# A change to a kernel

A Trainium2 kernel in raw Bass. Each change is traced through the code before it is run; then its result is given, and at the end why.

## The inputs

From the reference program:

~~~python
D_MODEL = 1024
BATCH = 1
SEQ = 1024
DEPTH = 2
N_MIXERS = 2
PLE_DIM = 256
EPS = 1e-6
NEG_BIG = -1e30
A_HEADS = 16
A_KV_HEADS = 4
A_GROUP = A_HEADS // A_KV_HEADS
A_HEAD_DIM = D_MODEL // A_HEADS
A_WIDTH = A_HEADS * A_HEAD_DIM
A_KV_WIDTH = A_KV_HEADS * A_HEAD_DIM
A_IN = A_WIDTH + 2 * A_KV_WIDTH + A_WIDTH
WINDOW = 128
BLOCK = 128
B_HEADS = 16
B_NOPE = 64
B_ROPE = 32
B_VDIM = 64
B_WIDTH = B_HEADS * B_VDIM
Q_LORA = 384
KV_LORA = 256
B_IN = Q_LORA + KV_LORA + B_ROPE + B_WIDTH
ROPE_THETA = 10000.0
Q_BLOCK = 128
N_A = (DEPTH + 1) // 2
N_B = DEPTH // 2
DEPTH_2 = 1
SSM_HEADDIM = 64
SSM_HEADS = 16
SSM_INNER = SSM_HEADS * SSM_HEADDIM
SSM_GROUPS = 2
SSM_HPG = SSM_HEADS // SSM_GROUPS
SSM_STATE = 64
CONV_K = 4
CHUNK = 128
CONV_DIM = SSM_INNER + 2 * SSM_GROUPS * SSM_STATE
ATT_HEADS = 8
ATT_HEADDIM = 128
ATT_INNER = ATT_HEADS * ATT_HEADDIM
N_BRANCHES = 2
IN_COLS = int(sum(IN_SPLITS))
_drawn_inputs = setup_inputs
def setup_inputs(seed=0):
    out = dict(first_inputs(seed))
    for name, value in second_inputs(seed + 1).items():
        if name != "x":
            out[name + "_2"] = value
    return out
def setup_inputs(seed=0):
    import zlib
    import numpy as np
    out = dict(_drawn_inputs(seed))
    spreads = {}
    factors = {'norm_g': 4.57,
     'a_sink': 45.376,
     'b_q_norm': 8.0,
     'b_kv_norm': 8.0,
     'ple_norm_g': 4.572,
     'b_ada_2': 7.773,
     'norm_w_2': 4.378,
     'conv_b_2': 25.476,
     'd_skip_2': 38.096,
     'ssm_norm_w_2': 6.324,
     'b_gate_2': 31.485}
    for name, (base, spread) in spreads.items():
        noise = np.random.default_rng([zlib.crc32(name.encode()), seed]).standard_normal(out[name].shape)
        drawn = base * np.exp(spread * noise) if base else spread * noise
        out[name] = __import__('jax').numpy.asarray(drawn.astype(out[name].dtype))
    for name, factor in factors.items():
        out[name] = (out[name] * factor).astype(out[name].dtype)
    return out
~~~

## The kernel

This version passes the check below. Parts that the changes do not touch are left out, as marked.

~~~python
from contextlib import ExitStack
import concourse.bass as bass
from concourse import mybir
F32 = mybir.dt.float32
F32R = mybir.dt.float32r
ALU = mybir.AluOpType
ACT = mybir.ActivationFunctionType
AX = mybir.AxisListType.X
P = 128
T = 1024
H = 512
EPS = 1e-6
NEG = -1e30
A_HD, A_KV, A_GRP = 64, 4, 4
B_HEADS = 16
B_SCALE = 96.0 ** -0.5
C_SCALE = 128.0 ** -0.5
Z_SSM, XBC, DT, Q_ATT, K_ATT, V_ATT, Z_ATT, F_ATT, G_LOG = 0, 1024, 2304, 2320, 3344, 4368, 5392, 6416, 6424
STOP = None
def weight_plan():
    pl = []
    def add(name, arr, j, K, *cols):
        pl.append((name, arr, j, K, cols))
    def full(name, arr, j, K, c0, n):
# ... lines 25 to 39 stand in the diff
    add("brope", "b_w_in", 0, 1024, (None, 64), (640, 672), (656, 672), (640, 656))
    full("bz", "b_w_in", 0, 1024, 672, 8)
# ... lines 42 to 56 left out
    W = "w_in_2"
    add("dtf", W, None, 1024, (DT, DT + 16), (F_ATT, F_ATT + 8))
    full("xbc", W, None, 1024, XBC, 10)
    full("zs", W, None, 1024, Z_SSM, 8)
# ... lines 61 to 68 stand in the diff
        add("ga", W, None, 1024, (G_LOG + 1024 + 128 * n, G_LOG + 1152 + 128 * n))
    full("co", "w_out_2", None, 1024, 0, 8)
# ... lines 71 to 75 left out
VOFF = {}
_o = 0
for _n, _w in VECS:
    VOFF[_n] = _o
    _o += _w
NV = _o
class Queue:
    def __init__(self, eng, sem):
        self.eng, self.sem, self.n, self.seen = eng, sem, 0, {}
    def wait(self, *toks):
        for t in toks:
            if t is None:
                continue
            if isinstance(t, list):
                self.wait(*t)
                continue
            s, v = t
            if self.seen.get(s.name, 0) < v:
                self.seen[s.name] = v
                self.eng.wait_ge(s, v)
    def do(self, fn, *toks, inc=True):
        self.wait(*toks)
        ins = fn(self.eng)
        if not inc:
            return None
        self.n += 1
        ins.then_inc(self.sem, 1)
        return (self.sem, self.n)
    def last(self):
        return (self.sem, self.n)
def build(nc, xT, pT, wflat, wada, vecs, rows, cst, abias, tabs, out, stop=None):
    PLAN = weight_plan()
    WOFF = [0]
# ... lines 109 to 111 left out
    with root:
# ... lines 113 to 118 left out
        def sb(shape, dt=F32):
            n = 4
            for d in shape[1:]:
                n *= d
            n = -(-n // 32) * 32
            cur[0] += n
            return at(cur[0] - n, shape, dt)
        def region(off):
            c = [off]
            def f(shape, dt=F32):
                n = 4
                for d in shape[1:]:
                    n *= d
                n = -(-n // 32) * 32
                c[0] += n
                assert c[0] <= 229344, c[0]
                return at(c[0] - n, shape, dt)
            return f
        def sem(name):
            return root.enter_context(nc.semaphore(name))
        ps = root.enter_context(nc.psum_tensor("ps", [P, 8, H], F32))
        pe, dv = Queue(nc.tensor, sem("s_pe")), Queue(nc.vector, sem("s_dv"))
        ac, po = Queue(nc.scalar, sem("s_ac")), Queue(nc.gpsimd, sem("s_po"))
        sp = Queue(nc.sync, None)
        dsem = {}
        dcount = {}
        def dma(key, dst, src, *toks):
            if key not in dsem:
                dsem[key] = sem("d_" + key)
                dcount[key] = 0
            s = dsem[key]
            dcount[key] += 16
            sp.do(lambda e: e.dma_start(dst, src).then_inc(s, 16), *toks, inc=False)
            return (s, dcount[key])
# ... lines 153 to 155 left out
        RAWN, WN = 2, 2
# ... lines 157 to 160 left out
        ident, tri, mneg = csb[:, 0, :], csb[:, 1, :], csb[:, 2, :]
# ... lines 162 to 164 left out
        vec = sb([P, NV])
        row = sb([P, 16])
        eps = sb([P, 1])
        RA = sb([P, T])
        NT = 4
# ... lines 170 to 176 stand in the diff
        Uh, Ul = at(UO, [P, 8, T], F32R), at(UO + 32768, [P, 8, T], F32R)
        OG = at(OO, [P, 8, T])
        hT = at(YO, [P, 8, T])
        tfree = [[] for _ in range(NT)]
        tcur = [0]
        def tmp_get():
            i = tcur[0] % NT
            tcur[0] += 1
            return i, tmp[i][:, :], tfree[i]
        def v(name, k):
            return vec[:, VOFF[name] + k:VOFF[name] + k + 1]
        bfree = [[] for _ in range(8)]
        c_vec = dma("cst", vec[:, :], vecs)
        c_csb = dma("cst", csb[:, :, :], cst.rearrange("a p n -> p a n"))
        c_all = dma("cst", row[:, :], rows[:, 576:592])
        t_one = dv.do(lambda e: e.memset(ones[:, :], 1.0))
# ... lines 193 to 202 stand in the diff
            po.wait(t)
            return t
        def w_load(i):
# ... lines 206 to 208 left out
            src = wflat[WOFF[i]:WOFF[i] + P * n].rearrange("(p c) -> p c", p=P)
            wl_tok[i] = dma(f"w{i % RAWN}", raw[i % RAWN][:, 0:n], src, ws_tok.get(i - RAWN))
        def w_split(i):
            if i >= len(PLAN):
# ... lines 213 to 220 stand in the diff
        for i in range(WN):
            w_split(i)
# ... lines 223 to 236 left out
        def mm(o, l, r, start, stop, tok):
            f = lambda e: e.matmul(o, l, r, start=start, stop=stop)
            return pe.do(f, inc=tok)
        def mm3(o, lh, ll, rh, rl, first, last, tok=None):
            mm(o, lh, rh, first, False, False)
            mm(o, lh, rl, False, False, False)
            return mm(o, ll, rh, False, last, last if tok is None else tok)
# ... lines 244 to 247 left out
        lbank = [0]
# ... lines 249 to 254 left out
        def lin_fm(name, U, evac, bs=None):
            i, hi, lo, nk, m, wt = w_get(name)
            pe.wait(wt)
            for hf in range(2):
                b = bank_get(bs)
                pe.wait(bfree[b])
                o = ps[0:m, b, :]
                sl = slice(hf * H, hf * H + H)
                for k in range(nk):
                    pe.wait(U.tok[k][hf])
                    t = mm3(o, hi[:, k, :], lo[:, k, :], U.hi[:, k, sl], U.lo[:, k, sl], k == 0, k == nk - 1)
                if hf == 1:
                    w_done(i, t)
                bfree[b] = evac(hf, o, t)
                yield
        def lin_tm(name, U, evac, bs=None):
            i, hi, lo, nk, m, wt = w_get(name)
            pe.wait(wt)
            per = min(8, H // m)
            for t0 in range(0, 8, per):
                b = bank_get(bs)
                pe.wait(bfree[b])
                for tt in range(per):
                    o = ps[:, b, tt * m:(tt + 1) * m]
                    tk = slice((t0 + tt) * P, (t0 + tt + 1) * P)
                    for k in range(nk):
                        pe.wait(U.tok[k][(t0 + tt) // 4])
# ... lines 282 to 286 left out
        def run(g):
            for _ in g:
                pass
# ... lines 290 to 292 left out
        def sq_add(hf, src, tok):
            sl = slice(hf * H, hf * H + H)
            if st["i"][hf] == 0:
                t = ac.do(lambda e: e.activation(RA[:, sl], src, ACT.Square), tok, st["acc"][hf])
            else:
                i, tt, fr = tmp_get()
                a = ac.do(lambda e: e.activation(tt, src, ACT.Square), tok, fr)
                t = dv.do(lambda e: e.tensor_tensor(RA[:, sl], RA[:, sl], tt, ALU.add), a, st["acc"][hf])
                tfree[i] = [t]
            st["i"][hf] += 1
            st["acc"][hf] = [t]
        def sq_rstd(hf, bs=None):
            sl = slice(hf * H, hf * H + H)
            b = bank_get(bs)
            pe.wait(bfree[b], st["acc"][hf], t_one)
            t = mm(ps[:, b, :], ones[:, :], RA[:, sl], True, True, True)
            n = st["n"]
            a = ac.do(lambda e: e.activation(RA[:, sl], ps[:, b, :], ACT.Ln, bias=eps[:, 0:1], scale=1.0 / n), t)
            bfree[b] = [a]
            r = ac.do(lambda e: e.activation(RA[:, sl], RA[:, sl], ACT.Exp, scale=-0.5), a)
            return r
# ... lines 314 to 320 left out
        def split_ps(hi, lo, src, tok, *free, scale=None):
            if scale is None:
                a = ac.do(lambda e: e.activation(hi, src, ACT.Copy), tok, *free)
                b = dv.do(lambda e: e.tensor_tensor(lo, src, hi, ALU.subtract), a, *free)
            else:
                a = ac.do(lambda e: e.activation(hi, src, ACT.Copy, scale=scale), tok, *free)
                b = dv.do(lambda e: e.scalar_tensor_tensor(lo, src, scale, hi, ALU.mult, ALU.subtract), a, *free)
            return [a, b]
        def normed(U, src, gain, n, rt, shift=None, ufree=()):
            for hf in range(2):
                sl = slice(hf * H, hf * H + H)
                for k in range(n):
                    i, tt, fr = tmp_get()
                    t = dv.do(lambda e, tt=tt, k=k, sl=sl: e.scalar_tensor_tensor(
                        tt, src(k)[:, sl], gain(k), RA[:, sl], ALU.mult, ALU.mult), rt[hf], fr)
                    if shift is not None:
# ... lines 337 to 358 stand in the diff
        def fence_all():
            f = fence()
            for q in (dv, ac, po, sp):
                q.wait(f)
        outs = []
        def half(hf):
            return slice(hf * H, hf * H + H)
        def dump(tile_of, tok):
            for k in range(8):
                outs.append(dma("out", out[k * P:(k + 1) * P, :], tile_of(k), tok))
# ... lines 369 to 375 left out
        def residual_out(name, U, hT, htok, sums=True):
# ... lines 377 to 386 left out
        U = Act(Uh, Ul, 8)
# ... lines 388 to 390 left out
        phase_norm_in(U, hT, lambda k: v("norm_g0", k), htok)
        fA = fence()
# ... lines 393 to 399 stand in the diff
        sm = [Y([P, 24]) for _ in range(2)]
        for q in (ac, dv, sp, po):
            q.wait(fA)
        lbanks[:] = [0, 1]
        vtok = []
        for blk in range(2):
            def ev(t0, per, o, t, blk=blk):
                oo = o.rearrange("p (a m) -> p a m", a=per)
                r = split_ps(Vh[:, t0:t0 + per, blk * P:(blk + 1) * P], Vl[:, t0:t0 + per, blk * P:(blk + 1) * P], oo, t)
# ... lines 409 to 419 stand in the diff
                return r
# ... lines 421 to 432 stand in the diff
                nk = (hi_b - lo_b + 1) * P
                c0 = (lo_b - b + 1) * P
                S, M = sc[b % 2], sm[b % 2]
                mxs = []
                for r in range(4):
# ... lines 438 to 447 stand in the diff
                    mxs.append(d)
                sk = row[:, 4 * g:4 * g + 4]
                d = dv.do(lambda e: e.tensor_tensor(M[:, 4:8], M[:, 0:4], sk, ALU.max), mxs)
                d1 = dv.do(lambda e: e.tensor_scalar(M[:, 8:12], M[:, 4:8], -1.0, None, ALU.mult), d)
                d2 = dv.do(lambda e: e.tensor_tensor(M[:, 12:16], sk, M[:, 8:12], ALU.add), d1)
                ex = []
                for r in range(4):
# ... lines 455 to 465 stand in the diff
                S = sc[b % 2]
                ev, trs = [], []
                for r in range(4):
                    bank = (6, 0)[r % 2]
                    pe.wait(bfree[bank], nt[r])
# ... lines 471 to 479 left out
                pe.wait(bfree[bank], ev, vtok)
# ... lines 481 to 486 left out
                pt_free = [t]
                qs = slice(b * P, b * P + P)
                ov = o.rearrange("p (i two q) -> p i two q", i=2, two=2)
                fr = []
# ... lines 491 to 505 stand in the diff
        f1 = fence()
        lbanks[:] = [0, 1, 2, 3]
        for k in range(8):
# ... lines 509 to 515 stand in the diff
            PP = Act(Ph, Pl, 2)
            f = fence()
            ft = [pe.last()]
            prev = f
            for k in range(2):
                t = dma("p", praw[:, :], pT[j, k * P:(k + 1) * P, :], prev)
# ... lines 522 to 566 stand in the diff
                        d = dv.do(lambda e, dst=dst, src=src, k=k: e.scalar_tensor_tensor(
                            dst, src, cs[:, k:k + 1], dst, ALU.mult, ALU.add), t, prev[c])
# ... lines 569 to 572 left out
            pe.wait(bfree[b], prev)
            for i in range(24):
                t = mm(ps[:, b, i:i + 1], acc[:, i * P:(i + 1) * P], ones[:, 0:1], True, True, i == 23)
            d = dv.do(lambda e: e.tensor_tensor(ada[:, :], ps[:, b, 0:24], vec[:, VOFF["bada"]:VOFF["bada"] + 24], ALU.add), t)
# ... lines 577 to 587 stand in the diff
                    sp.wait((dsem[k], dcount[k]))
        if stop == "A":
            dump(lambda k: hT[:, k, :], fence())
            return close()
        rt = [sq_rstd(0), sq_rstd(1)]
# ... lines 593 to 598 left out
        Y = region(YO)
# ... lines 600 to 626 left out
        kr_tok = [[], []]
# ... lines 628 to 633 left out
        dv.wait(tkt)
        run(lin_fm("brope", U, ev_rope))
        fence_all()
        og_tok = [[[], []] for _ in range(8)]
        for n in range(8):
            run(lin_fm("bz", U, ev_silu(lambda hf, n=n: OG[:, n, half(hf)], og_tok[n])))
# ... lines 640 to 655 stand in the diff
        slot_free = [[], []]
        v_tok, v_free = [], []
        def proj_head(h):
# ... lines 659 to 670 left out
            yield from lin_fm("hk", CK, ev_k, pbank)
        def proj_pair():
# ... lines 673 to 689 stand in the diff
                ks = half(c)
                t = mm3(ps[:, 2 * w + c, :], Qs[s][0][0:96, qs], Qs[s][1][0:96, qs], Ks[s][0][0:96, ks], Ks[s][1][0:96, ks], True, True, c == 1)
# ... lines 692 to 708 stand in the diff
            bfree[4] = bfree[5] = r
            pt_tok[i] = r
        def s3(p):
# ... lines 712 to 753 stand in the diff
        htok = [dma(f"x{k}", hT[:, k, :], hd[k], hw[-1]) for k in range(8)]
        U = Act(Uh, Ul, 8)
# ... lines 756 to 762 left out
        rt = [sq_rstd(0), sq_rstd(1)]
# ... lines 764 to 771 left out
        for hf in range(2):
            for k in range(8):
                sq_add(hf, hT[:, k, half(hf)], x_tok[k])
        rt = [sq_rstd(0), sq_rstd(1)]
        normed(U, lambda k: hT[:, k, :], lambda k: gsc[:, k:k + 1], 8, rt, shift=lambda k: ada[:, k:k + 1], ufree=[pe.last(), t_ada])
        fence_all()
        X = region(OO)
        XS = X([P, 8, T])
        BT, CT = X([P, T]), X([P, T])
# ... lines 781 to 785 left out
        ML = [X([P, T]) for _ in range(2)]
        CP = X([P, T])
        xin = [at(MLO, [P, 3 + T]), at(MLO + 4128, [P, 3 + T])]
        XD = X([P, H])
# ... lines 790 to 821 left out
        def cumsums():
            b = bank_get()
            pe.wait(bfree[b], af_tok)
# ... lines 825 to 842 left out
        for n in range(10):
            dst = XS[:, n, :] if n < 8 else (BT, CT)[n - 8][:, :]
            cp = []
            def ev(hf, o, t, n=n, dst=dst, cp=cp):
# ... lines 847 to 849 left out
                d_h = dst[:, half(hf)]
# ... lines 851 to 853 left out
                for j in (1, 2, 3):
                    d = dv.do(lambda e, j=j: e.scalar_tensor_tensor(d_h, x[:, s0 + j:s0 + j + H], vec[:, w + j:w + j + 1], d_h,
# ... lines 856 to 864 stand in the diff
        for q in (ac, po, dv, pe):
            q.wait(xb_tok[0], xb_tok[9], cum_tok, dv.last())
        bk_tok = []
        for c2 in range(2):
            b = bank_get()
            pe.wait(bfree[b], xb_tok[8])
# ... lines 871 to 876 left out
        ys_tok = [[[], []] for _ in range(8)]
        gfree = []
        for g in range(2):
            rg = slice(64 * g, 64 * g + 64)
            xd_tok = []
            for c in range(8):
                b = bank_get()
                pe.wait(bfree[b], [xb_tok[4 * g + j] for j in range(4)])
# ... lines 885 to 893 left out
            for c2 in range(2):
                b = bank_get()
                pe.wait(bfree[b], xb_tok[8], xb_tok[9])
# ... lines 897 to 906 left out
            for c in range(7):
# ... lines 908 to 911 left out
                pe.wait(bfree[b], p1, bk_tok)
# ... lines 913 to 922 left out
            for r in range(8):
# ... lines 924 to 926 left out
                for hf in range(2):
                    b = bank_get()
                    pe.wait(bfree[b])
# ... lines 930 to 943 left out
                pe.wait(md_, cpd, xd_tok, ps_tok)
                vr = slice(64 * (h % 2), 64 * (h % 2) + 64)
                for hf in range(2):
                    b = bank_get()
                    pe.wait(bfree[b])
# ... lines 949 to 961 left out
            gfree = [pe.last()]
# ... lines 963 to 975 stand in the diff
        YS = Act(Y([P, 8, T], F32R), Y([P, 8, T], F32R), 8)
        rt = [sq_rstd(0), sq_rstd(1)]
# ... lines 978 to 980 left out
            return close()
        mw = []
        for n in range(8):
            got = [None, None]
            def ev_s(hf, o, t):
                got[hf] = (o, t)
# ... lines 987 to 993 stand in the diff
                tfree[i] = [w]
                bfree[2 * (n % 2) + hf] = [d]
                return [a]
            run(lin_fm("ps", YS, ev_s, [2 * (n % 2), 2 * (n % 2) + 1]))
            run(lin_fm("gs", U, ev_g, [4, 5, 6, 7]))
        fence_all()
        Y = region(YO)
        Qs = [(Y([P, T], F32R), Y([P, T], F32R)) for _ in range(2)]
        Ks = [(Y([P, T], F32R), Y([P, T], F32R)) for _ in range(2)]
        Vh, Vl = Y([P, 8, P], F32R), Y([P, 8, P], F32R)
        PTh, PTl = Y([P, 8, 256], F32R), Y([P, 8, 256], F32R)
        Pm = [Y([P, T]) for _ in range(2)]
        FB = [Y([P, T]), RA]
        bm = Y([P, 16])
        pbank = [7]
        q_tok = [[[], []], [[], []]]
        k_tok = [[[], []], [[], []]]
        z_tok = [[[], []] for _ in range(8)]
# ... lines 1012 to 1014 left out
        def proj_head(h):
# ... lines 1016 to 1025 left out
            for hf in range(2):
                b = pbank[0]
                pe.wait(bfree[b])
# ... lines 1029 to 1031 left out
                fr = []
                for c in range(4):
                    cc = 4 * hf + c
                    fr.append(ac.do(lambda e, c=c, cc=cc: e.activation(FB[s][:, cc * P:(cc + 1) * P], ps[:, b, c * P:(c + 1) * P], ACT.Identity,
                                                                      bias=noff[:, cc, h:h + 1], scale=-1.0), t, f_free[s]))
# ... lines 1037 to 1043 stand in the diff
                oo = o.rearrange("p (a m) -> p a m", a=per)
                r = split_ps(Vh[:, t0:t0 + per, :], Vl[:, t0:t0 + per, :], oo, t, v_free)
# ... lines 1046 to 1052 stand in the diff
            s, w = h % 2, i % 2
            nk = (b + 1) * P
            qs = slice(b * P, b * P + P)
            pe.wait(bfree[2 * w], bfree[2 * w + 1], q_tok[s][b // 4], k_tok[s][0], k_tok[s][1])
# ... lines 1057 to 1060 left out
            t = mm(ps[:, 2 * w + b // 4, (b % 4) * P:(b % 4 + 1) * P], idr[:, :], mnr[:, :], False, True, True)
            if b == 7:
# ... lines 1063 to 1077 stand in the diff
            for j in range(b + 1):
                o = ps[:, 4 + j // 4, (j % 4) * P:(j % 4 + 1) * P]
                t = pe.do(lambda e, o=o, j=j: e.transpose(o, Pm[w][:, j * P:(j + 1) * P], ident), inc=(j == b))
            p_free[w] = [t]
            src = ps[:, 4:6, :].rearrange("p a (j q) -> p (a j) q", j=4)[:, 0:b + 1, :]
            cs = slice((b % 2) * P, (b % 2) * P + P)
            r = split_ps(PTh[:, 0:b + 1, cs], PTl[:, 0:b + 1, cs], src, t, pt_free)
            bfree[4] = bfree[5] = r
            pt_tok[i] = r
        def s3(p):
            h, pb = divmod(p, 4)
            nonlocal pt_free
            pe.wait(bfree[6], pt_tok[2 * p], pt_tok[2 * p + 1], v_tok)
            n = 2 * pb + 2
            for j in range(n):
                q0 = 0 if j < n - 1 else P
                t = mm3(ps[:, 6, q0:256], Vh[:, j, :], Vl[:, j, :], PTh[:, j, q0:256], PTl[:, j, q0:256], j == 0, j == n - 1)
            pt_free = [t]
            if pb == 3:
                v_free[:] = [t]
            g = OG[:, h, pb * 256:pb * 256 + 256]
# ... lines 1099 to 1104 stand in the diff
        for i in range(64 + 4):
            if i < 64:
                if i % 8 == 0:
                    if bg is not None:
                        run(bg)
                    bg = proj_head(i // 8 + 1) if i // 8 + 1 < 8 else None
                s1(i)
            if i >= 3 and i % 2 and (i - 3) // 2 < 32:
                s3((i - 3) // 2)
                if i % 8 == 1 and i < 64:
# ... lines 1115 to 1120 stand in the diff
                    run(bg)
        fence_all()
        OS = Act(at(YO, [P, 8, T], F32R), at(YO + 32768, [P, 8, T], F32R), 8)
        og_split(OS, OG, og_out)
        mg_tok = [[[], []] for _ in range(8)]
        for n in range(8):
            got = [None, None]
            def ev_s(hf, o, t):
                got[hf] = (o, t)
# ... lines 1130 to 1136 stand in the diff
                bfree[2 * (n % 2) + hf] = [d]
                p1 = po.do(lambda e: e.tensor_tensor(dst, dst, tt, ALU.add), d, r)
                tfree[i] = [p1]
                mg_tok[n][hf] = [p1]
                return [a]
            run(lin_fm("pa", OS, ev_s, [2 * (n % 2), 2 * (n % 2) + 1]))
            run(lin_fm("ga", U, ev_g, [4, 5, 6, 7]))
        U = Act(Uh, Ul, 8)
        og_split(U, OG, mg_tok, pe.last())
        fence_all()
# ... lines 1147 to 1156 left out
        rt = [sq_rstd(0), sq_rstd(1)]
        for hf in range(2):
# ... lines 1159 to 1169 left out
        _, name, j, K, cols = it
# ... lines 1171 to 1177 left out
    src = {"norm_g0": f["norm_g"][0], "norm_g1": f["norm_g"][1], "pn0": f["ple_norm_g"][0], "pn1": f["ple_norm_g"][1],
           "fng": f["final_norm_g"], "bqn": f["b_q_norm"][0], "bkn": f["b_kv_norm"][0], "nw2": f["norm_w_2"],
           "ssn": f["ssm_norm_w_2"], "fnw2": f["final_norm_w_2"], "bg": f["b_gate_2"], "cb": f["conv_b_2"],
           "c": f["c_2"][0], "bada": f["b_ada_2"], "dsk": np.repeat(f["d_skip_2"], 64)}
# ... lines 1182 to 1212 left out
~~~

## The check

Each version is built for the chip and then run in the instruction-level simulator with its race detector on. The run must end, and the outputs must be finite and agree with the reference within bounds. A version can fail by a data race, a semaphore race, a deadlock, NaN or inf, wrong values, a read of memory that it has not written, or a refusal by the build. The simulator fills memory that was never written with NaN and refuses most reads of bytes that still belong to an earlier tile.

## Change 1, to the kernel above

~~~diff
--- before.py
+++ after.py
@@ -25,15 +25,14 @@
         for i in range(n):
             add(name, arr, j, K, (c0 + 128 * i, c0 + 128 * i + 128))
     full("av", "a_w_in", 0, 1024, 1280, 2)
+    full("az", "a_w_in", 0, 1024, 1536, 8)
     for g in range(A_KV):
         add("ak", "a_w_in", 0, 1024, (1024 + 64 * g, 1088 + 64 * g), (1024 + 64 * g, 1088 + 64 * g))
         full("aq", "a_w_in", 0, 1024, 256 * g, 2)
-        full("az", "a_w_in", 0, 1024, 1536 + 256 * g, 2)
     full("ao", "a_w_out", 0, 1024, 0, 8)
     def ple(j):
-        for n in range(8):
-            add("gate", "ple_w_gate", j, 1024, (128 * n, 128 * n + 128))
-            add("ple", "ple_w", j, 256, (128 * n, 128 * n + 128))
+        full("ple", "ple_w", j, 256, 0, 8)
+        full("gate", "ple_w_gate", j, 1024, 0, 8)
     ple(0)
     full("bq", "b_w_in", 0, 1024, 0, 3)
     full("bkv", "b_w_in", 0, 1024, 384, 2)
@@ -61,8 +60,9 @@
     for n in range(8):
         add("ps", "w_proj_ssm_2", None, 1024, (128 * n, 128 * n + 128))
         add("gs", W, None, 1024, (G_LOG + 128 * n, G_LOG + 128 * n + 128))
+    full("fz", W, None, 1024, Z_ATT, 8)
     for h in range(8):
-        for nm, c in (("fq", Q_ATT), ("fk", K_ATT), ("fz", Z_ATT), ("fv", V_ATT)):
+        for nm, c in (("fq", Q_ATT), ("fk", K_ATT), ("fv", V_ATT)):
             add(nm, W, None, 1024, (c + 128 * h, c + 128 * h + 128))
     for n in range(8):
         add("pa", "w_proj_att_2", None, 1024, (128 * n, 128 * n + 128))
@@ -170,7 +170,7 @@
         tmp = [sb([P, H]) for _ in range(NT)]
         ada = sb([P, 24])
         gsc = sb([P, 8])
-        bgn = sb([P, 16])
+        bgn = vec[:, VOFF["bg"]:VOFF["bg"] + 16]
         UO = cur[0]
         OO = UO + 65536
         YO = OO + 32768
@@ -193,10 +193,8 @@
         t_eps = dv.do(lambda e: e.memset(eps[:, :], EPS))
         t_idr = dv.do(lambda e: e.tensor_copy(idr[:, :], ident), c_all)
         t_mnr = dv.do(lambda e: e.tensor_copy(mnr[:, :], mneg), c_all)
-        t_bgn = dv.do(lambda e: e.tensor_scalar(bgn[:, :], vec[:, VOFF["bg"]:VOFF["bg"] + 16], -1.0, None, ALU.mult), c_all)
-        t_cst = [c_all, t_one, t_eps, t_idr, t_mnr, t_bgn]
         for q in (pe, ac, po, dv):
-            q.wait(c_all, t_bgn)
+            q.wait(c_all, t_mnr)
         wl_tok, ws_tok, wd_tok = {}, {}, {}
         def po_part(fn, *toks):
             t = po.do(fn, *toks, po.last())
@@ -213,8 +211,8 @@
                 return
             n = block_width(PLAN[i])
             r, hi, lo = raw[i % RAWN][:, 0:n], whi[i % WN][:, 0:n], wlo[i % WN][:, 0:n]
-            a = po.do(lambda e: e.tensor_copy(hi, r), wl_tok[i], wd_tok.get(i - WN))
-            ws_tok[i] = po.do(lambda e: e.tensor_tensor(lo, r, hi, ALU.subtract), a)
+            a = ac.do(lambda e: e.activation(hi, r, ACT.Copy), wl_tok[i], wd_tok.get(i - WN))
+            ws_tok[i] = po.do(lambda e: e.tensor_tensor(lo, r, hi, ALU.subtract), a, wd_tok.get(i - WN))
             w_load(i + RAWN)
         for i in range(RAWN):
             w_load(i)
@@ -337,22 +335,14 @@
                         t = ac.do(lambda e, tt=tt, k=k: e.activation(tt, tt, ACT.Identity, bias=shift(k)), t)
                     U.tok[k][hf] = split(U.hi[:, k, sl], U.lo[:, k, sl], tt, t, *ufree)
                     tfree[i] = list(U.tok[k][hf])
-        def gate_of(src, tok, bias=None):
+        def gate_of(src, tok, bias=0.0):
             i, tt, fr = tmp_get()
-            if bias is None:
-                a = ac.do(lambda e: e.activation(tt, src, ACT.Exp, scale=-1.0), tok, fr)
-            else:
-                a = ac.do(lambda e: e.activation(tt, src, ACT.Exp, scale=-1.0, bias=bias), tok, fr)
-            b = po.do(lambda e: e.tensor_scalar(tt, tt, 1.0, 1.0, ALU.add, ALU.mult), a)
-            c = dv.do(lambda e: e.reciprocal(tt, tt), b)
-            return i, tt, c, a
+            a = ac.do(lambda e: e.activation(tt, src, ACT.Sigmoid, bias=bias), tok, fr)
+            return i, tt, a
         def ev_silu(dst, otok):
             def f(hf, o, t):
-                i, tt, c, _ = gate_of(o, t)
-                d = dv.do(lambda e: e.tensor_tensor(dst(hf), o, tt, ALU.mult), c)
-                tfree[i] = [d]
-                otok[hf] = [d]
-                return [d]
+                otok[hf] = [ac.do(lambda e: e.activation(dst(hf), o, ACT.Silu), t)]
+                return otok[hf]
             return f
         def fence():
             return [pe.last(), dv.last(), ac.last(), po.last()] + [(dsem[k], dcount[k]) for k in dsem if k[0] != "w"]
@@ -393,7 +383,7 @@
         Y = region(YO)
         Vh, Vl = Y([P, 8, 256], F32R), Y([P, 8, 256], F32R)
         Kh, Kl = Y([P, T], F32R), Y([P, T], F32R)
-        Qh, Ql = Y([P, 2, T], F32R), Y([P, 2, T], F32R)
+        QQ = Y([P, 4, T], F32R)
         sc = [Y([P, 4, 384]) for _ in range(2)]
         PTh, PTl = Y([P, 3, 4, P], F32R), Y([P, 3, 4, P], F32R)
         bia = Y([P, 4, 384])
@@ -409,11 +399,14 @@
                 vtok.extend(r)
                 return r
             run(lin_tm("av", U, ev))
+        z_tok = [[[], []] for _ in range(8)]
+        for n in range(8):
+            run(lin_fm("az", U, ev_silu(lambda hf: OG[:, n, half(hf)], z_tok[n])))
         og_tok = [[[], []] for _ in range(8)]
         qk_free, sc_free, pt_free, bia_free = [], [[], []], [], []
         for g in range(A_KV):
             btok = dma("ab", bia[:, :, :], abias[4 * g:4 * g + 4].rearrange("a p n -> p a n"), bia_free)
-            ktok, qtok, ztok = [], [], [[[], []], [[], []]]
+            ktok, qtok = [], []
             def ev_k(hf, o, t):
                 r = split_ps(Kh[:, half(hf)], Kl[:, half(hf)], o, t, qk_free)
                 ktok.extend(r)
@@ -421,12 +414,12 @@
             run(lin_fm("ak", U, ev_k))
             for i in range(2):
                 def ev_q(hf, o, t, i=i):
-                    r = split_ps(Qh[:, i, half(hf)], Ql[:, i, half(hf)], o, t, qk_free, scale=0.125)
+                    r = []
+                    for w in range(2):
+                        r += split_ps(QQ[0:64, 2 * i + w, half(hf)], QQ[64:128, 2 * i + w, half(hf)], o[64 * w:64 * w + 64], t, qk_free, scale=0.125)
                     qtok.extend(r)
                     return r
                 run(lin_fm("aq", U, ev_q))
-            for i in range(2):
-                run(lin_fm("az", U, ev_silu(lambda hf, i=i: OG[:, 2 * g + i, half(hf)], ztok[i])))
             state = {}
             def s1(b):
                 lo_b, hi_b = max(b - 1, 0), min(b + 1, 7)
@@ -438,10 +431,10 @@
                     bank = 2 + r
                     pe.wait(bfree[bank], ktok, qtok)
                     o = ps[:, bank, 0:nk]
-                    q0 = (r % 2) * 64
                     ks = slice(lo_b * P, lo_b * P + nk)
                     qs = slice(b * P, b * P + P)
-                    t = mm3(o, Qh[q0:q0 + 64, r // 2, qs], Ql[q0:q0 + 64, r // 2, qs], Kh[q0:q0 + 64, ks], Kl[q0:q0 + 64, ks], True, True)
+                    mm(o, QQ[:, r, qs], Kh[:, ks], True, False, False)
+                    t = mm(o, QQ[:, r, qs], Kl[:, ks], False, True, True)
                     d = dv.do(lambda e, o=o, r=r: e.tensor_tensor_reduce(
                         S[:, r, 0:nk], o, bia[:, r, c0:c0 + nk], 1.0, NEG, ALU.add, ALU.max, M[:, r:r + 1]), t, btok, sc_free[b % 2])
                     bfree[bank] = [d]
@@ -455,11 +448,15 @@
                     ex.append(ac.do(lambda e, r=r: e.activation(S[:, r, 0:nk], S[:, r, 0:nk], ACT.Exp, bias=M[:, 8 + r:9 + r],
                                                                accum_out=M[:, 16 + r:17 + r]), d1, d2))
                 es = ac.do(lambda e: e.activation(M[:, 12:16], M[:, 12:16], ACT.Exp), d2)
+                state[b] = (lo_b, nk // P, es, ex)
+            def s1b(b):
+                lo_b, nb, es, ex = state[b]
+                S, M, nk = sc[b % 2], sm[b % 2], nb * P
                 d = dv.do(lambda e: e.tensor_tensor(M[:, 16:20], M[:, 16:20], M[:, 12:16], ALU.add), es, ex)
                 d = dv.do(lambda e: e.reciprocal(M[:, 20:24], M[:, 16:20]), d)
                 nt = [po.do(lambda e, r=r: e.tensor_scalar(S[:, r, 0:nk], S[:, r, 0:nk], M[:, 20 + r:21 + r], 1.0, ALU.mult, ALU.mult), d, ex[r])
                       for r in range(4)]
-                state[b] = (lo_b, nk // P, nt)
+                state[b] = (lo_b, nb, nt)
             def s2(b):
                 nonlocal pt_free
                 lo_b, nb, nt = state.pop(b)
@@ -491,15 +488,18 @@
                 for w in range(2):
                     dst = OG[64 * w:64 * w + 64, 2 * g:2 * g + 2, qs]
                     fr.append(dv.do(lambda e, dst=dst, w=w: e.tensor_tensor(dst, ov[:, :, w, :], dst, ALU.mult), t,
-                                    [ztok[i][b // 4] for i in range(2)]))
+                                    [z_tok[2 * g + i][b // 4] for i in range(2)]))
                 for i in range(2):
                     og_tok[2 * g + i][b // 4] = fr
                 bfree[bank] = fr
             s1(0)
+            s1b(0)
             for b in range(8):
                 if b < 7:
                     s1(b + 1)
                 s2(b)
+                if b < 7:
+                    s1b(b + 1)
             qk_free = [pe.last()]
             bia_free = [dv.last()]
         og_split(U, OG, og_tok, pe.last())
@@ -509,7 +509,7 @@
             htok[k] = dma(f"x{k}", hT[:, k, :], xT[k * P:(k + 1) * P, :], f1 if k == 0 else None)
         sq_begin(T)
         residual_out("ao", U, hT, htok)
-        def phase_ple(j, U, hT):
+        def phase_ple(j, U, hT, bg=None):
             lbanks[:] = [0, 1, 2, 3]
             Y = region(YO + 32768)
             Ph, Pl, praw = Y([P, 2, T], F32R), Y([P, 2, T], F32R), Y([P, T])
@@ -522,45 +522,46 @@
                 r = split(Ph[:, k, :], Pl[:, k, :], praw[:, :], t, f)
                 PP.tok[k] = [r, r]
                 prev = r
-            rt = [sq_rstd(0), sq_rstd(1)]
-            normed(U, lambda k: hT[:, k, :], lambda k: v("pn%d" % j, k), 8, rt, ufree=ft)
+            pp_tok = [[[], []] for _ in range(8)]
+            for n in range(8):
+                def ev_p(hf, o, t):
+                    pp_tok[n][hf] = [dv.do(lambda e: e.tensor_copy(OG[:, n, half(hf)], o), t, f)]
+                    return pp_tok[n][hf]
+                run(lin_fm("ple", PP, ev_p))
+                if n == 0:
+                    rt = [sq_rstd(0), sq_rstd(1)]
+                    normed(U, lambda k: hT[:, k, :], lambda k: v("pn%d" % j, k), 8, rt, ufree=ft)
             sq_begin(T, *[t for k in range(8) for hf in range(2) for t in U.tok[k][hf]])
             for n in range(8):
-                got = [None, None]
                 def ev_g(hf, o, t):
-                    i, tt, c, a = gate_of(o, t)
-                    got[hf] = (i, tt, c)
-                    return [a]
-                def ev_p(hf, o, t, n=n):
-                    i, tt, c = got[hf]
-                    d = dv.do(lambda e: e.tensor_tensor(tt, o, tt, ALU.mult), t, c)
+                    i, tt, c = gate_of(o, t)
+                    d = dv.do(lambda e: e.tensor_tensor(tt, OG[:, n, half(hf)], tt, ALU.mult), pp_tok[n][hf], c)
                     hs = hT[:, n, half(hf)]
-                    d2 = po.do(lambda e: e.tensor_tensor(hs, hs, tt, ALU.add), d, [U.tok[n][hf]])
+                    d2 = dv.do(lambda e: e.tensor_tensor(hs, hs, tt, ALU.add), d, U.tok[n][hf])
                     tfree[i] = [d2]
                     sq_add(hf, hs, d2)
-                    return [d]
+                    return [c]
                 run(lin_fm("gate", U, ev_g))
-                run(lin_fm("ple", PP, ev_p))
+                if bg is not None:
+                    next(bg, None)
         def phase_ada():
-            Y = region(OO)
+            Y = region(YO + 53248)
             acc = Y([P, 3072])
-            ar = [Y([P, T]) for _ in range(2)]
+            ar = [Y([P, 512]) for _ in range(2)]
             cs = Y([P, 8])
-            f = fence()
-            for q in (ac, dv, po, sp):
-                q.wait(f)
             cv = vec[:, VOFF["c"]:VOFF["c"] + 8]
             a = ac.do(lambda e: e.activation(cs[:, :], cv, ACT.Exp, scale=-1.0))
             a = dv.do(lambda e: e.tensor_scalar(cs[:, :], cs[:, :], 1.0, None, ALU.add), a)
             a = dv.do(lambda e: e.reciprocal(cs[:, :], cs[:, :]), a)
             a = dv.do(lambda e: e.tensor_tensor(cs[:, :], cs[:, :], cv, ALU.mult), a)
             fr = [[], []]
-            prev = [a, a, a]
+            prev = [a] * 6
             n = 0
             for k in range(8):
-                for c in range(3):
-                    t = dma(f"ada{n % 2}", ar[n % 2][:, :], wada[k * P:(k + 1) * P, c * T:(c + 1) * T], fr[n % 2])
-                    dst, src = acc[:, c * T:(c + 1) * T], ar[n % 2][:, :]
+                yield
+                for c in range(6):
+                    t = dma(f"ada{n % 2}", ar[n % 2][:, :], wada[k * P:(k + 1) * P, c * H:(c + 1) * H], fr[n % 2])
+                    dst, src = acc[:, c * H:(c + 1) * H], ar[n % 2][:, :]
                     if k == 0:
                         d = dv.do(lambda e, dst=dst, src=src: e.tensor_scalar(dst, src, cs[:, 0:1], None, ALU.mult), t, a)
                     else:
@@ -577,11 +578,11 @@
             bfree[b] = [d]
             d = dv.do(lambda e: e.scalar_tensor_tensor(gsc[:, :], ada[:, 8:16], 1.0, vec[:, VOFF["nw2"]:VOFF["nw2"] + 8],
                                                        ALU.add, ALU.mult), d)
-            return d
-        def finish(tile_of, tok):
-            dump(tile_of, tok)
-        phase_ple(0, U, hT)
-        t_ada = phase_ada()
+            t_ada.append(d)
+        t_ada = []
+        bg = phase_ada()
+        phase_ple(0, U, hT, bg)
+        run(bg)
         def close():
             for k in dsem:
                 if k[:2] in ("ou", "hd", "x2", "md"):
@@ -640,16 +641,14 @@
         fence_all()
         R = region(UO)
         Qs = [(R([P, T], F32R), R([P, T], F32R)) for _ in range(2)]
-        Vh, Vl = R([P, 8, 192], F32R), R([P, 8, 192], F32R)
+        VV = R([P, 8, 2, P], F32R)
         PT = [(R([P, 8, 256], F32R), R([P, 8, 256], F32R)) for _ in range(2)]
         qtab = R([P, T])
-        Pm = [Y([P, T]) for _ in range(2)]
-        bm = Y([P, 4])
+        Pm = [Y([P, T]), Y([P, T]), R([P, T])]
+        bm = Y([P, 16])
         qt_tok = dma("tab", qtab[:, :], tabs[1])
-        t1 = dv.do(lambda e: e.memset(Vh[:, :, 64:128].bitcast(F32), 1.0))
-        t1 = dv.do(lambda e: e.memset(Vl[:, :, 64:128].bitcast(F32), 0.0))
         dv.wait(qt_tok)
-        pe.wait(t1, kr_tok[0], kr_tok[1])
+        pe.wait(kr_tok[0], kr_tok[1])
         pbank = [7]
         q_tok = [[[], []], [[], []]]
         k_tok = [[[], []], [[], []]]
@@ -673,17 +672,16 @@
             v_tok.clear()
             def ev(t0, per, o, t):
                 src = o.rearrange("p (a two m) -> p a two m", a=per, two=2)
-                d = Vh[:, t0:t0 + per, :].rearrange("p a (b m) -> p a b m", b=3)[:, :, 0:3:2, :]
-                dl = Vl[:, t0:t0 + per, :].rearrange("p a (b m) -> p a b m", b=3)[:, :, 0:3:2, :]
+                d, dl = VV[:, t0:t0 + per, :, 0:64], VV[:, t0:t0 + per, :, 64:128]
                 a = ac.do(lambda e: e.activation(d, src, ACT.Copy), t, v_free)
                 b = dv.do(lambda e: e.tensor_tensor(dl, src, d, ALU.subtract), a, v_free)
                 v_tok.extend([a, b])
                 return [a, b]
             run(lin_tm("hv", CK, ev, pbank))
-        exp_tok, p_free, pt_tok, pt_free = {}, [[], []], {}, [[], []]
+        exp_tok, rc_tok, sc_tok, p_free, pt_tok, pt_free = {}, {}, {}, [[], [], []], {}, [[], []]
         def s1(i):
             h, b = divmod(i, 8)
-            s, w = h % 2, i % 2
+            s, w, u = h % 2, i % 2, i % 3
             qs = slice(b * P, b * P + P)
             pe.wait(bfree[2 * w], bfree[2 * w + 1], q_tok[s][b // 4], k_tok[s][0], k_tok[s][1])
             for c in range(2):
@@ -692,17 +690,24 @@
             if b == 7:
                 slot_free[s] = [t]
             o = ps[:, 2 * w:2 * w + 2, :].rearrange("p a n -> p (a n)")
-            d = dv.do(lambda e: e.tensor_reduce(bm[:, w:w + 1], o, AX, ALU.max, negate=True), t, exp_tok.get(i - 2))
-            a = ac.do(lambda e: e.activation(Pm[w][:, :], o, ACT.Exp, bias=bm[:, w:w + 1]), d, p_free[w])
+            c0 = 4 * u
+            d = dv.do(lambda e: e.tensor_reduce(bm[:, c0:c0 + 1], o, AX, ALU.max, negate=True), t, exp_tok.get(i - 3))
+            a = ac.do(lambda e: e.activation(Pm[u][:, :], o, ACT.Exp, bias=bm[:, c0:c0 + 1], accum_out=bm[:, c0 + 1:c0 + 2]), d, p_free[u],
+                      rc_tok.get(i - 3))
             bfree[2 * w] = bfree[2 * w + 1] = [a]
             exp_tok[i] = a
+        def s1b(i):
+            u = i % 3
+            c0 = 4 * u
+            rc_tok[i] = dv.do(lambda e: e.reciprocal(bm[:, c0 + 2:c0 + 3], bm[:, c0 + 1:c0 + 2]), exp_tok[i], sc_tok.get(i - 3))
+            sc_tok[i] = po.do(lambda e: e.tensor_scalar(Pm[u][:, :], Pm[u][:, :], bm[:, c0 + 2:c0 + 3], 1.0, ALU.mult, ALU.mult), rc_tok[i])
         def s2(i):
-            b, w, pr = i % 8, i % 2, (i // 2) % 2
-            pe.wait(bfree[4], bfree[5], exp_tok[i])
+            b, u, pr = i % 8, i % 3, (i // 2) % 2
+            pe.wait(bfree[4], bfree[5], sc_tok[i])
             for j in range(8):
                 o = ps[:, 4 + j // 4, (j % 4) * P:(j % 4 + 1) * P]
-                t = pe.do(lambda e, o=o, j=j: e.transpose(o, Pm[w][:, j * P:(j + 1) * P], ident), inc=(j == 7))
-            p_free[w] = [t]
+                t = pe.do(lambda e: e.transpose(o, Pm[u][:, j * P:(j + 1) * P], ident), inc=(j == 7))
+            p_free[u] = [t]
             src = ps[:, 4:6, :].rearrange("p a (j q) -> p (a j) q", j=4)
             cs = slice((b % 2) * P, (b % 2) * P + P)
             r = split_ps(PT[pr][0][:, :, cs], PT[pr][1][:, :, cs], src, t, pt_free[pr])
@@ -712,42 +717,46 @@
             h, pr = p // 4, p % 2
             odd = h % 2
             pe.wait(bfree[6], pt_tok[2 * p], pt_tok[2 * p + 1], v_tok)
-            o = ps[:, 6, 0:256]
-            cs = slice(64 * odd, 64 * odd + 128)
+            mm(ps[:, 6, 0:256], VV[:, 0, odd, :], PT[pr][0][:, 0, :], True, False, False)
             for j in range(8):
-                t = mm3(o, Vh[:, j, cs], Vl[:, j, cs], PT[pr][0][:, j, :], PT[pr][1][:, j, :], j == 0, j == 7)
+                mm(ps[0:64, 6, 0:256], VV[:, j, odd, 0:64], PT[pr][1][:, j, :], False, False, False)
+                if j:
+                    t = mm(ps[:, 6, 0:256], VV[:, j, odd, :], PT[pr][0][:, j, :], False, j == 7, j == 7)
             pt_free[pr] = [t]
             if p % 8 == 7:
                 v_free[:] = [t]
             qs = slice((p % 4) * 256, (p % 4) * 256 + 256)
-            vr, sr = slice(64 * odd, 64 * odd + 64), slice(64 - 64 * odd, 128 - 64 * odd)
+            vr = slice(64 * odd, 64 * odd + 64)
             i, tt, fr = tmp_get()
             n, hf = h // 2, (p % 4) // 2
-            d = dv.do(lambda e: e.reciprocal(tt[vr, 0:256], o[sr]), t, fr)
             g = OG[vr, n, qs]
-            d2 = po_part(lambda e: e.tensor_tensor(g, g, tt[vr, 0:256], ALU.mult), d, og_tok[n][hf])
+            a = ac.do(lambda e: e.activation(tt[vr, 0:256], ps[64:128, 6, 0:256], ACT.Copy), t, fr)
+            d = dv.do(lambda e: e.tensor_tensor(tt[vr, 0:256], ps[0:64, 6, 0:256], tt[vr, 0:256], ALU.add), a)
+            d2 = dv.do(lambda e: e.tensor_tensor(g, tt[vr, 0:256], g, ALU.mult), d, og_tok[n][hf])
             tfree[i] = [d2]
-            d3 = dv.do(lambda e: e.tensor_tensor(g, o[vr], g, ALU.mult), d2)
-            bfree[6] = [d3]
-            og_out[n][hf].append(d3)
+            bfree[6] = [d]
+            og_out[n][hf].append(d2)
         og_out = [[[], []] for _ in range(8)]
         proj_pair()
         run(proj_head(0))
         bg = None
-        for i in range(8 * B_HEADS + 4):
-            if i < 8 * B_HEADS:
+        NI = 8 * B_HEADS
+        for i in range(NI + 5):
+            if i < NI:
                 if i % 8 == 0:
                     if bg is not None:
                         run(bg)
                     bg = proj_head(i // 8 + 1) if i // 8 + 1 < B_HEADS else None
                 s1(i)
-            if 1 <= i <= 8 * B_HEADS:
-                s2(i - 1)
-            if i >= 3 and i % 2 and (i - 3) // 2 < 4 * B_HEADS:
-                s3((i - 3) // 2)
-                if i % 16 == 1 and i < 8 * B_HEADS:
+            if 2 <= i < NI + 2:
+                s2(i - 2)
+            if i < NI:
+                s1b(i)
+            if i >= 4 and i % 2 == 0 and (i - 4) // 2 < NI // 2:
+                s3((i - 4) // 2)
+                if i % 16 == 2 and 2 < i < NI:
                     proj_pair()
-            if 2 <= i % 8 <= 5 and bg is not None:
+            if 3 <= i % 8 <= 6 and bg is not None:
                 next(bg, None)
         fence_all()
         lbanks[:] = [0, 1, 2, 3]
@@ -856,9 +865,7 @@
                                                                     ALU.mult, ALU.add), d)
                 if hf == 1:
                     xin_free[n % 2] = [d]
-                i, tt, c, _ = gate_of(d_h, d)
-                r = po.do(lambda e: e.tensor_tensor(d_h, d_h, tt, ALU.mult), c)
-                tfree[i] = [r]
+                r = ac.do(lambda e: e.activation(d_h, d_h, ACT.Silu), d)
                 xb_tok[n].append(r)
                 return [a]
             run(lin_fm("xbc", U, ev))
@@ -963,13 +970,13 @@
         sq_begin(T, dv.last())
         for n in range(8):
             def ev(hf, o, t, n=n):
-                i, tt, c, _ = gate_of(o, t)
-                d = dv.do(lambda e: e.tensor_tensor(tt, o, tt, ALU.mult), c)
+                i, tt, fr = tmp_get()
+                a = ac.do(lambda e: e.activation(tt, o, ACT.Silu), t, fr)
                 y = XS[:, n, half(hf)]
-                p1 = po.do(lambda e: e.tensor_tensor(y, y, tt, ALU.mult), d, ys_tok[n][hf])
-                tfree[i] = [p1]
-                sq_add(hf, y, p1)
-                return [d]
+                d = dv.do(lambda e: e.tensor_tensor(y, y, tt, ALU.mult), a, ys_tok[n][hf])
+                tfree[i] = [d]
+                sq_add(hf, y, d)
+                return [a]
             run(lin_fm("zs", U, ev))
         fence_all()
         Y = region(YO)
@@ -987,7 +994,7 @@
                 return []
             def ev_g(hf, o, t, n=n):
                 o1, t1 = got[hf]
-                i, tt, c, a = gate_of(o, t, bias=bgn[:, n:n + 1])
+                i, tt, c = gate_of(o, t, bias=bgn[:, n:n + 1])
                 d = dv.do(lambda e: e.tensor_tensor(tt, o1, tt, ALU.mult), c, t1)
                 w = dma(f"md{i}", md[n, :, half(hf)], tt, d)
                 mw.append(w)
@@ -1037,7 +1044,6 @@
                 bfree[b] = fr
                 f_tok[s] += fr
                 yield
-            yield from lin_fm("fz", U, ev_silu(lambda hf: OG[:, h, half(hf)], z_tok[h]), pbank)
         def proj_v():
             v_tok.clear()
             def ev(t0, per, o, t):
@@ -1046,7 +1052,7 @@
                 v_tok.extend(r)
                 return r
             run(lin_tm("fv", U, ev, pbank))
-        sc_tok, p_free, pt_tok, pt_free = {}, [[], []], {}, []
+        ex_tok, sc_tok, p_free, pt_tok, pt_free = {}, {}, [[], []], {}, []
         og_out = [[[], []] for _ in range(8)]
         def s1(i):
             h, b = divmod(i, 8)
@@ -1063,15 +1069,18 @@
                 slot_free[s] = [t]
             o = ps[:, 2 * w:2 * w + 2, :].rearrange("p a n -> p (a n)")[:, 0:nk]
             S, c0 = Pm[w], 4 * (i % 4)
-            m, nm, sm_, rc = (bm[:, c0 + x:c0 + x + 1] for x in range(4))
+            m, nm, sm_ = (bm[:, c0 + x:c0 + x + 1] for x in range(3))
             d = dv.do(lambda e: e.tensor_tensor_reduce(S[:, 0:nk], o, FB[s][:, 0:nk], 1.0, 3.0 * NEG, ALU.add, ALU.max, m), t, f_tok[s], p_free[w])
             bfree[2 * w] = bfree[2 * w + 1] = [d]
             if b == 7:
                 f_free[s] = [d]
             d = dv.do(lambda e: e.tensor_scalar(nm, m, -1.0, None, ALU.mult), d)
             a = ac.do(lambda e: e.activation(S[:, 0:nk], S[:, 0:nk], ACT.Exp, bias=nm, accum_out=sm_), d)
-            d = dv.do(lambda e: e.reciprocal(rc, sm_), a)
-            sc_tok[i] = po.do(lambda e: e.tensor_scalar(S[:, 0:nk], S[:, 0:nk], rc, 1.0, ALU.mult, ALU.mult), d)
+            ex_tok[i] = a
+        def s1b(i):
+            nk, S, c0 = (i % 8 + 1) * P, Pm[i % 2], 4 * (i % 4)
+            d = dv.do(lambda e: e.reciprocal(bm[:, c0 + 3:c0 + 4], bm[:, c0 + 2:c0 + 3]), ex_tok[i])
+            sc_tok[i] = dv.do(lambda e: e.tensor_scalar(S[:, 0:nk], S[:, 0:nk], bm[:, c0 + 3:c0 + 4], None, ALU.mult), d)
         def s2(i):
             b, w = i % 8, i % 2
             pe.wait(bfree[4], bfree[5], sc_tok[i])
@@ -1099,6 +1108,8 @@
             d = dv.do(lambda e: e.tensor_tensor(g, ps[:, 6, 0:256], g, ALU.mult), t, z_tok[h][pb // 2])
             bfree[6] = [d]
             og_out[h][pb // 2].append(d)
+        for n in range(8):
+            run(lin_fm("fz", U, ev_silu(lambda hf: OG[:, n, half(hf)], z_tok[n]), [0, 1, 2, 3]))
         run(proj_head(0))
         proj_v()
         bg = None
@@ -1115,6 +1126,8 @@
                     proj_v()
             if 1 <= i <= 64:
                 s2(i - 1)
+            if i < 64:
+                s1b(i)
             if 1 <= i % 8 <= 7 and bg is not None:
                 next(bg, None)
                 if i % 8 == 7:
@@ -1130,7 +1143,7 @@
                 return []
             def ev_g(hf, o, t, n=n):
                 o1, t1 = got[hf]
-                i, tt, c, a = gate_of(o, t, bias=bgn[:, 8 + n:9 + n])
+                i, tt, c = gate_of(o, t, bias=bgn[:, 8 + n:9 + n])
                 dst = OG[:, n, half(hf)]
                 r = dma(f"mr{n}{hf}", dst, md[n, :, half(hf)], mw, OS.tok[n][hf])
                 d = dv.do(lambda e: e.tensor_tensor(tt, o1, tt, ALU.mult), c, t1)
~~~

### Trace

1. Hunks in order.
   - PLAN: "az" moves ahead of the g loop, "ple" is grouped before "gate", and "fz" moves ahead of the C heads.
   - `bgn` becomes a slice of `vec`. The `t_bgn` wait becomes `t_mnr`.
   - `w_split`: the hi copy moves from po to ac.
   - `gate_of` and `ev_silu`: Sigmoid and Silu on ac.
   - A: `Qh, Ql` become `QQ`, "az" is hoisted, and `s1` is cut into `s1` and `s1b`.
   - `phase_ple`: "ple" results are parked in OG. `phase_ada` becomes a generator at YO+53248 with no fence.
   - B: `VV`, three `Pm`, `bm` of 16 columns, `s1b`, new matmuls in bank 6, and a loop shifted by one.
   - xbc and zs: Silu on ac.
   - C: "fz" hoisted, `s1b` on dv.

2. PLAN against consumption. A runs av x2, then az x8, then per g ak and aq x2, which matches. `1536 + 128n` equals the old `1536 + 256g + 128i` with n = 2g+i. `phase_ple` runs eight "ple", then eight "gate", which matches. C runs eight fz, then fq, fk (head 0), fv. At i=8 the bg for head 1 is finished and the bg for head 2 is created. At i=9 `proj_v` takes fv of head 1 before the first `next(bg)`. `proj_head` now yields six times or fewer from its printed parts, and `run(bg)` drains it. The order holds.

3. Constants. `vec` precedes `bgn`, and `c_all` is waited by pe, ac, po and dv. The old form was exp(-x-b), and the new one is sigmoid(x+b) with the unnegated slice, so the sign is right. `t_mnr` is the last dv constant and its count covers ones, eps and idr. Whether an unseen line still names `finish` or `t_cst` cannot be read here.

4. `w_split`. Is `hi` overwritten under the PE? The ac copy waits for `wd_tok.get(i - WN)`. The po subtraction waits for `a` and the same token. The weight wait and the raw reload depend on po's token, which follows ac's read. Every token comes from an earlier emission, so no cycle arises.

5. `QQ`. Size: 4·1024·4 = 16384, the same as Qh plus Ql. "ak" names its 64 columns twice, so Kh and Kl hold k on both halves. QQ·Kh gives qh·kh + ql·kh, and QQ·Kl adds the other two products, all in one group with start on the first. The lo write takes PSUM at partition 64w, SBUF `hi` at 0, output at 64. That is only one SBUF input, so the quadrant rule for two SBUF inputs does not bite.

   Do the engines collide in a bank? With w=0 dv reads partitions 0-63 while ac for w=1 may read 64-127 of the same bank. The Trainium skill's PSUM page measures collisions per bank and 32-partition quadrant, with different quadrants clean. Both only read, and the quadrants are disjoint. All four tokens go to `bfree`, so the PE waits for them.

6. A `s1b`. Trips: s1(0), s1b(0); b=0: s1(1), s2(0), s1b(1); b=6: s1(7), s2(6), s1b(7); b=7: s2(7). `state[b]` has its three-item form before each pop. For M of parity 0, s1b(0)'s po reads precede the transposes. `sc_free`, waited in s1(2), stands behind those (its assignment is left out, outside the change). The ac accumulators of s1(2) wait for d1, d2, later dv counts than s1b(0)'s add. Closed.

7. Hoisted az. `ev_silu` writes OG after ac waited `fA`. The lambda uses `n` within the same trip because `run` drains it. `s2` waits `z_tok[2 * g + i][b // 4]`.

8. `phase_ple`. OG was read by `og_split` before f. The dv copy waits `f`. `Ph, Pl, praw` take 8192+8192+4096 = 20480 from YO+32768, ending at YO+53248. `ft` is the PE count after "ao" read U, and `normed` waits for it. Gate: c reads PSUM and is returned; d waits `pp_tok` and c; d2 waits d and `U.tok`; `sq_add` waits d2. RA is first overwritten after `sq_begin` with all U tokens, which lie behind the RA reads.

9. `phase_ada`. acc starts at YO+53248 with 12288 bytes, ar at YO+65536 with 2·2048, cs at YO+69632, ending at YO+69664. Phase A reached YO+71872 (16384+8192+16384+12288+12288+6144+192), so it fits. Who orders the first writes without the fence?
   - The first ar DMAs have empty `fr`, but sp already waited f for the "p" load.
   - acc's first write waits that DMA.
   - cs overlays `bia`; ac waited f for the split of praw.

   Eight `next` calls run the preamble and k=0..6; `run(bg)` does k=7 and the reduction. `prev` has six entries for c=0..5. Each ada semaphore has one DMA in flight, because the next waits for the consumer. `t_ada` is a list, and `wait` accepts nested lists. The opening lines of B that reuse YO are left out; no verdict rests on them.

10. B space. Qs 16384 + VV 8192 + PT 32768 + qtab 4096 + Pm 4096 = 65536, exactly up to OO. In Y, `bm` grows from 32 to 64 bytes, while the base shrank by 64 with `bgn`, a net fall of 32.

11. B pipeline. Iteration i emits s1(i), s2(i-2), s1b(i), and s3((i-4)/2) on even i. s1(3) reuses Pm[0]: it waits `p_free[0]` from s2(0), emitted at i=2. Its max waits exp_tok(0), its accumulator waits rc_tok(0), and s1b(3)'s reciprocal waits sc_tok(0). The transposes wait `sc_tok[i]`, which is behind the exp. s3(0) at i=4 needs pt_tok 0 and 1, made at i=2 and 3. s2(4) at i=6 writes PT[0] after s3(0). Last: s2(127) at i=129, s3(63) at i=130, inside range(133).

    proj_pair runs at i=18, right after s3(7) sets `v_free` and before s3(8) at 20. The bg for head 3 first advances at i=19, so the weight order survives.

12. B matmuls. Bank 6: the first writes all 128 rows with start; rows 0-63 hold Vh·PTh and rows 64-127 hold Vl·PTh. The 64-column ones add Vh·PTl to rows 0-63, whose bits are set. The j=7 full product is last and incremented. ac copies rows 64-127 into `tt[vr]`, dv adds rows 0-63 with one PSUM and one SBUF input, and `bfree[6] = [d]` is behind a, so the two readers are ordered. Normalisation is already in Pm, so the absent ones columns are not needed. `ev` writes both halves of VV for both heads, so no byte is unwritten.

13. xbc and zs. Silu in place waits d, and consumers hold `xb_tok`. The wait on `xb_tok[9]` is now an ac count covering all earlier ones. In zs d waits a and `ys_tok`. Both return a token of the only PSUM reader.

14. C. fz writes OG in banks 0-3 after `fence_all`, and s1(0) waits `bfree` of its banks. s1b(i) reads columns of slot i%4 behind `ex_tok`, and the scaling waits for the reciprocal. s2(i-1) at iteration i has its `sc_tok`. s1(i+2) waits `p_free`. Closed.

15. Forecast. No fault was met. The riskiest new access is the unfenced ada region, closed by sp's wait in `dma("p", praw[:, :], ..., prev)` with prev = f. Next is the ac/dv read of one bank in `ev_q`, separated by quadrant. What remains is unseen lines, a stricter bank rule, or the accuracy of Silu and Sigmoid. The version is expected to pass.

Verdict before the run: it passes the check (chance of passing: 80 in 100).

### Result

The version failed with a data race.

~~~text
PsumBankConflict: PSUM bank conflict (core 0): PE WRITE(ps) and the earlier Activation READ(ps) both use PSUM bank 4, partitions 0-31, and nothing orders them: the earlier instruction is Activation instruction #1388 and engine PE is only synchronized with Activation instructions through #1387.
Prior Instruction I-21009 : ACT Activation wait:S[s_ac]>=1382 out=[dt.float32@t18_66_set:[[512, 128], [1, 512]]] in=[dt.float32@ps_set+2048:[[4096, 128], [1, 512]], dt.float32@t11_59_set+69:[[175, 128], [1, 1]], 1, 0] func=ActivationFunctionType.Sigmoid  update:S[s_ac]++1
Current Instruction I-21106 :  PE Matmult out=[dt.float32@ps_set+2048:[[4096, 128], [1, 512]]] in=[dt.float32r@t21_69_set+512:[[8192, 128], [1, 512]], dt.float32r@t3_51_set:[[1024, 128], [1, 128]]] start_tensor_calc=True stop_tensor_calc=False tile_size=(128, 128) tile_position=(0, 0) 
~~~

## Trying a fix

The PE write of bank 4 is unordered after Activation #1388, a Sigmoid with a `vec` bias; PE knows ACT only through #1387. Gates with bias and bank 4 belong to "gs" and "ga". `gate_of` now returns three items, and both `ev_g` bodies unpack `i, tt, c`, yet still end in `return [a]`. That `a` is an outer name, likely an old token, so `bfree[b]` omits the Sigmoid. Step 8 found `c` returned only in `phase_ple`. Both gates must return `c`.

A related slip: the PE operand offset 512 is half 1, in bank 4, so the bank ring likely stands at an odd phase. Then "ps" half 1 sits in bank `2 * (n % 2)`, freed by half 0's `d`. The hoisted "fz" reuses bank 2 right after. The later `d` must free both banks.

~~~diff
--- before.py
+++ after.py
@@ -1000,6 +1000,6 @@
                 mw.append(w)
                 tfree[i] = [w]
-                bfree[2 * (n % 2) + hf] = [d]
-                return [a]
+                bfree[2 * (n % 2)] = bfree[2 * (n % 2) + 1] = [d]
+                return [c]
             run(lin_fm("ps", YS, ev_s, [2 * (n % 2), 2 * (n % 2) + 1]))
             run(lin_fm("gs", U, ev_g, [4, 5, 6, 7]))
@@ -1152,5 +1152,5 @@
                 tfree[i] = [p1]
                 mg_tok[n][hf] = [p1]
-                return [a]
+                return [c]
             run(lin_fm("pa", OS, ev_s, [2 * (n % 2), 2 * (n % 2) + 1]))
             run(lin_fm("ga", U, ev_g, [4, 5, 6, 7]))
~~~

The returned `c` is the token of the only reader of the gate's bank, so the next write there waits for it. Both "ps" banks end with half 1's `d`, a later count on dv than half 0's, which covers either order of banks. All these waits name earlier instructions, so no cycle arises, and no memory is added. The remaining risk is a later fault in C or the tail, or accuracy; a pass is likely. Chance of passing: 85 in 100.

The patched version passed the check.

The message names the Sigmoid's read as the one that the PE did not wait for, and the pass shows that the edits together suffice; the patched version was not run on a chip. The outer assignment of `a` stands in lines left out; that the build got past `return [a]` shows that such a name exists. Returning `c` in both `ev_g` bodies cures it and keeps every part of the change. Freeing both "ps" banks with the later `d` rests on a guess at the left-out `bank_get`. No run tested that line alone, so a fault there is not proven, and it may add more order than needed.

## Why change 1 failed

The deciding rule is that accesses by two engines to one PSUM bank and the same 32-partition quadrant need an order. The Trainium skill's PSUM page agrees for the chip: a TensorE write that overlaps a ScalarE read of one bank and quadrant raises an error and the read can return wrong values, and the hardware does not arbitrate. Before the change, `a` was the token of the Exp that read `o`.

The trace in hindsight. Step 3 examined the `bgn` gates only for sign, and step 1 said "`gate_of` and `ev_silu`: Sigmoid and Silu on ac" without the new three-value return. No step visited either `ev_g` hunk in the merges. Step 14 stopped at C's attention loop, and step 13 checked returned tokens only for xbc and zs. Step 14 also leaned on `fence_all` for "fz", but `fence_all` makes only dv, ac, po and sp wait; the PE's writes to banks 0-3 have to be held by `bfree`, which step 14 did not check for "fz".

Step 8 checked exactly this for the PLE gate, where the diff does change `return [a]`; the same look at the other two callers would have shown the loss. Step 15's "No fault was met" thus rested on an incomplete walk.

To carry over. When a helper's return tuple shrinks, check at every caller that each name dropped from the unpacking is not still used, above all as the token that frees a PSUM bank: in a nested function it can resolve silently to an older outer variable.
